# A change to a kernel

A Trainium2 kernel in raw Bass. Each change is traced through the code before it is run; then its result is given, and at the end why.

## The inputs

From the reference program:

~~~python
D_MODEL = 1024
BATCH = 1
SEQ = 256
DEPTH = 2
N_MIXERS = 2
CONV_WIDTH = 3
HEAD_DIM = 64
N_Q_HEADS = D_MODEL // HEAD_DIM
N_KV_HEADS = 4
GROUP = N_Q_HEADS // N_KV_HEADS
WINDOW = 128
BLOCK = 128
D_FF = ((8 * D_MODEL // 3 + 255) // 256) * 256
QKV_WIDTH = (N_Q_HEADS + 2 * N_KV_HEADS) * HEAD_DIM
N_CONV_LAYERS = (DEPTH + 1) // 2
N_ATTN_LAYERS = DEPTH // 2
EPS = 1e-6
DEPTH_2 = 1
N_HEADS = 8
HEAD_DIM_2 = D_MODEL // N_HEADS
ATTN_WIDTH = N_HEADS * HEAD_DIM_2
ROT_DIM = HEAD_DIM_2 // 4
ROPE_THETA = 500000.0
MOBA_BLOCK = 256
MOBA_TOPK = 3
Q_CHUNK = 32
LRU_WIDTH = D_MODEL
LRU_BLOCKS = 4
LRU_BLOCK_WIDTH = LRU_WIDTH // LRU_BLOCKS
CONV_WIDTH_2 = 4
LRU_C = 8.0
D_FF_2 = 4 * D_MODEL
NORM_EPS = 1e-6
MASK_VALUE = -1e30
SPLITS = (ATTN_WIDTH, 2 * ATTN_WIDTH, 3 * ATTN_WIDTH,
          3 * ATTN_WIDTH + LRU_WIDTH, 3 * ATTN_WIDTH + 2 * LRU_WIDTH,
          3 * ATTN_WIDTH + 2 * LRU_WIDTH + D_MODEL)
IN_COLS = 3 * ATTN_WIDTH + 2 * LRU_WIDTH + 2 * D_MODEL
def setup_inputs(seed=0):
    out = dict(first_inputs(seed))
    for name, value in second_inputs(seed + 1).items():
        if name != "x":
            out[name + "_2"] = value
    return out
def setup_inputs(seed=0):
    import zlib
    import numpy as np
    out = dict(_drawn_inputs(seed))
    spreads = {}
    factors = {'attn_q_gain': 5.0,
     'attn_k_gain': 4.958,
     'attn_sinks': 27.234,
     'conv_b_2': 3.382,
     'b_rg_a_2': 58.897,
     'b_rg_i_2': 33.669,
     'mlp_post_norm_2': 2.728}
    for name, (base, spread) in spreads.items():
        noise = np.random.default_rng([zlib.crc32(name.encode()), seed]).standard_normal(out[name].shape)
        drawn = base * np.exp(spread * noise) if base else spread * noise
        out[name] = jnp.asarray(drawn.astype(out[name].dtype))
    for name, factor in factors.items():
        out[name] = (out[name] * factor).astype(out[name].dtype)
    return out
~~~

## The kernel

This version passes the check below. Parts that the changes do not touch are left out, as marked.

~~~python
from contextlib import ExitStack
import concourse.bass as bass
from concourse import mybir
import numpy as np
F32 = mybir.dt.float32
F32R = mybir.dt.float32r
ACT = mybir.ActivationFunctionType
ALU = mybir.AluOpType
AX = mybir.AxisListType
P = 128
TOK = 256
D = 1024
KT = D // P
WARMING = 5
EPS = 1e-6
# ... lines 16 to 22 left out
PIECE = 8 * P
# ... lines 24 to 31 left out
B0, T0 = {}, {}
_b = _t = 0
for _name, _n in BODIES:
    B0[_name], T0[_name] = _b, _t
# ... lines 36 to 57 left out
def vec_columns():
    at, out = 0, {}
# ... lines 60 to 68 left out
PAIRS1 = HEADS1 // 2
# ... lines 70 to 72 left out
def build(nc, bias_in_dram, x_in, stream, vecs_in, sinks_in, cons_in, out):
    with ExitStack() as ctx:
        sb = lambda n, s, d=F32: ctx.enter_context(nc.sbuf_tensor(n, s, d))
        sem = lambda n: ctx.enter_context(nc.semaphore(n))
        raw = sb("raw", [P, 4, 2 * PIECE])
        whi = sb("whi", [P, 4, 8, P], F32R)
        wlo = sb("wlo", [P, 4, 8, P], F32R)
        x = sb("x", [P, KT, TOK])
        xa = sb("xa", [P, KT, 2, TOK], F32R)
        xb = sb("xb", [P, KT, 2, TOK], F32R)
        spill = sb("spill", [P, 4, TOK])
        z = sb("z", [P, 4, TOK])
        act1 = sb("act1", [P, 2, TOK])
        gate = sb("gate", [P, 2, TOK])
        sq = sb("sq", [P, 2, TOK])
        ssum = sb("ssum", [P, TOK])
        lnms = sb("lnms", [P, TOK])
        rbc = sb("rbc", [P, TOK])
# ... lines 91 to 97 stand in the diff
        nlam8 = sb("nlam8", [P, KT])
        rtmp = sb("rtmp", [ROWS, 2, TOK])
        rcos = sb("rcos", [P, TOK])
        rsin = sb("rsin", [ROWS, TOK])
        upsq = sb("upsq", [P, 4, TOK])
        scratch = sb("scratch", [P, 1])
        lntok = sb("lntok", [P, 4])
        rtok = sb("rtok", [P, 4])
# ... lines 106 to 112 stand in the diff
        mt = region.enter_context(nc.sbuf_tensor("mt", [P, 2, D], F32))
        gb = region.enter_context(nc.sbuf_tensor("gb", [P, D], F32))
        diag = region.enter_context(nc.sbuf_tensor("diag", [P, 2, P], F32))
        msum = region.enter_context(nc.sbuf_tensor("msum", [P, 2, 2], F32))
# ... lines 117 to 121 left out
        u = region0.enter_context(nc.sbuf_tensor("u", [P, KT, TOK + 2], F32))
        cv = region0.enter_context(nc.sbuf_tensor("cv", [P, KT, TOK], F32))
        region0.close()
        region1 = ExitStack()
        sb1 = lambda n, s: region1.enter_context(nc.sbuf_tensor(n, s, F32))
        qkv = sb1("qkv", [P, 12, TOK])
# ... lines 128 to 139 stand in the diff
        sb2 = lambda n, s: region2.enter_context(nc.sbuf_tensor(n, s, F32))
        q2 = sb2("q2", [P, HEADS2, TOK])
        k2 = sb2("k2", [P, HEADS2, TOK])
        vtok2 = sb2("vtok2", [P, 2, D])
        xl = sb2("xl", [P, KT, TOK + 3])
        xc = sb2("xc", [P, KT, TOK])
        rr = sb2("rr", [P, KT, TOK])
        g2 = sb2("g2", [P, KT, TOK])
        ga = sb2("ga", [P, KT, TOK])
        gl = sb2("gl", [P, KT, TOK])
        sc2 = sb2("sc2", [P, 2, 3 * P])
        pr2 = sb2("pr2", [P, 2, 3 * P])
        pt2 = sb2("pt2", [P, 2, 3 * P])
        region2.close()
        mix = q2
# ... lines 155 to 160 stand in the diff
        ones_in = sem("ones_in")
        vecs_loaded = sem("vecs_loaded")
        x_loaded = [sem(f"x_loaded{i}") for i in range(4)]
        first_raw = [[sem(f"first_raw{i}_{c}") for c in range(2)] for i in range(1, 4)]
# ... lines 165 to 169 left out
        lo_ready = sem("lo_ready")
        piece_done = sem("piece_done")
# ... lines 172 to 176 left out
        emptied = sem("emptied")
# ... lines 178 to 189 left out
        tap_ready = sem("tap_ready")
        conv_step = sem("conv_step")
        cv_ready = sem("cv_ready")
# ... lines 193 to 199 stand in the diff
        head_ln = sem("head_ln")
        head_inv = sem("head_inv")
        k_ready = sem("k_ready")
        v_turned = sem("v_turned")
        v_ready = sem("v_ready")
# ... lines 205 to 211 stand in the diff
        normed = sem("normed")
        probs = sem("probs")
# ... lines 214 to 220 stand in the diff
        lam_step = sem("lam_step")
        lam_act = sem("lam_act")
        tables_ready = sem("tables_ready")
# ... lines 224 to 308 left out
        def _(sp):
            for i in range(4):
                sp.dma_start(x[:, 2 * i:2 * i + 2, :], x_in[:, 2 * i:2 * i + 2, :]).then_inc(x_loaded[i], 16)
                for c in QUARTERS[i]:
                    at = chunk_offset(c)
                    src = stream[at:at + 2 * P * PIECE].rearrange("(p n) -> p n", p=P)
# ... lines 315 to 317 left out
            def load(b, h, offset, size, waits):
# ... lines 319 to 325 left out
                src = stream[bass.ds(offset, P * size)].rearrange("(p n) -> p n", p=P)
# ... lines 327 to 375 left out
        def _(pe):
            def blocks(slot, X, tiles, dst, first, last, at=0):
                narrow = dst[:, 0:TOK]
                for i0 in range(0, len(tiles), 2):
                    pair = [(i, tiles[i]) for i in range(i0, min(i0 + 2, len(tiles)))]
                    for i, k in pair:
                        if dst.shape[1] == 2 * TOK:
                            pe.matmul(dst, whi[:, slot, at + i, :], X[:, k, :, :], start=first and i == 0, stop=False)
                        else:
                            pe.matmul(narrow, whi[:, slot, at + i, :], X[:, k, 0, :], start=first and i == 0,
                                      stop=False)
                            pe.matmul(narrow, whi[:, slot, at + i, :], X[:, k, 1, :], start=False, stop=False)
                    for i, k in pair:
                        ins = pe.matmul(narrow, wlo[:, slot, at + i, :], X[:, k, 0, :],
                                        start=False, stop=last and i == len(tiles) - 1)
                return ins
            ring = bank[0:4]
            def acc(i, wide=False):
                return ring[i % 4][:, 0:2 * TOK if wide else TOK]
# ... lines 395 to 410 left out
            def unit(slot, X, k0, t, dst, first, last):
                cols = slice(t * P, (t + 1) * P)
# ... lines 413 to 418 left out
            def first_body(name, X, norm, split, split_at, order):
                seen = 0
                for step in order:
                    if step == "norm":
                        if norm is not None:
                            stat(norm)
                        continue
                    a, b, p = step
                    n, tile = 4 * B0[name] + p, T0[name] + p
                    if a == 0:
                        pe.wait_ge(lo_ready, n + 1)
                        if tile >= 4:
                            pe.wait_ge(emptied, tile - 3)
                    for k in range(a, b):
                        if k >= seen:
                            pe.wait_ge(split, split_at + k + 1)
                            seen = k + 1
                        ins = blocks(p, X, [k], acc(p, name in S0), k == 0, k == KT - 1, at=k)
                    if b == KT:
                        ins.then_inc(piece_done, 1)
# ... lines 439 to 470 left out
            def quarters_body():
# ... lines 472 to 474 left out
                for a, b, p in order:
# ... lines 476 to 478 left out
                    else:
                        pe.wait_ge(lo_ready, 2 * c + 2)
                    pe.wait_ge(split_lo, SPLIT["mix0"] + b)
                    ins = blocks(p, xa, range(a, b), acc(p, True), a == 0, b == KT, at=a)
                    if b == KT:
                        ins.then_inc(piece_done, 1)
# ... lines 485 to 487 left out
            pe.wait_ge(small_in, 32)
            def c_tiles():
                for i in range(8):
                    pe.wait_ge(lo_ready, 4 * B0["c"] + i + 1)
                    pe.wait_ge(emptied, T0["c"] + i - 3)
                    blocks(i % 4, xa, range(8), acc(i), True, True).then_inc(piece_done, 1)
# ... lines 494 to 499 left out
            def head_sums(t):
                j = t if t < 2 else t - 2
                pe.wait_ge(head_sq, j + 1)
                if t < 2:
                    pe.matmul(bank[ATT + t][:, 0:TOK], con("half", P), sq[:, t, :],
                              start=True, stop=True).then_inc(head_stat, 1)
                else:
                    pe.wait_ge(head_ln, 2 if t == 4 else t - 2)
                    if t >= 7:
                        pe.wait_ge(pt_ready, t - 6)
                    for tb in range(2):
                        at = HSUM + 2 * tb
                        ins = pe.matmul(bank[ATT][:, at:at + 2], sq[:, t % 2, tb * P:(tb + 1) * P],
                                        con("half", P)[:, 0:P:P // 2], start=True, stop=True)
                    ins.then_inc(head_stat, 1)
            def q_tile(t, half):
                if half == 0:
                    pe.wait_ge(lo_ready, 4 * B0["qkv"] + t + 1)
                    pe.wait_ge(emptied, T0["qkv"] + t - 1)
                ins = blocks(t % 4, xa, range(4 * half, 4 * half + 4), q_bank(t), half == 0, half == 1, at=4 * half)
                if half == 1:
                    ins.then_inc(piece_done, 1)
            first_body("qkv", xa, NORM["mix1"], split_lo, SPLIT["mix1"], STAIR)
            for half in range(2):
                q_tile(4, half)
            head_sums(0)
            head_sums(1)
# ... lines 527 to 538 stand in the diff
                pe.wait_ge(emptied, T0["qkv"] + 4 + i + 1)
                for cols, q_cols, k_cols in ((slice(0, P), slice(0, P), slice(0, P)),
                                             (slice(P, 3 * P), slice(P, 2 * P), slice(0, 2 * P))):
                    for h in range(2):
                        rows = slice(64 * h, 64 * h + 64)
                        ins = pe.matmul(bank[h][:, cols], qkv[rows, 4 + i, q_cols],
# ... lines 545 to 605 stand in the diff
            gated_down("dn1", SPLIT["hid1"])
            def scores2(i):
                h = PAIRS1 + i
                pe.wait_ge(roped, 8 + i + 1)
                if i >= 2:
                    pe.wait_ge(masked, h - 1)
                else:
                    pe.wait_ge(rg_emptied, 16)
                b = bank[ATT + i % 2]
# ... lines 615 to 617 left out
            def turn2(i):
                h = PAIRS1 + i
# ... lines 620 to 628 left out
            def values2(i):
                h = PAIRS1 + i
                pe.wait_ge(pt_ready, h + 1)
                pe.wait_ge(emptied, T0["v2"] + (2 if i < 4 else 4))
                if i >= 1:
                    pe.wait_ge(att_lo, h)
                o = bank[OUT]
                v = [vtok2[:, tb, i * HD2:(i + 1) * HD2] for tb in range(2)]
                pt = pt2[:, i % 2, :]
                pe.matmul(o[:, 0:P], v[0], pt[:, 0:P], start=True, stop=True)
                pe.matmul(o[:, P:2 * P], v[0], pt[:, P:2 * P], start=True, stop=False)
                pe.matmul(o[:, P:2 * P], v[1], pt[:, 2 * P:3 * P], start=False, stop=True).then_inc(att_out, 1)
# ... lines 641 to 648 left out
            for r in range(4, AT["ba"]):
                n = R0 + r
                pe.wait_ge(lo_ready, n + 1)
                if AT["rg"] <= r < AT["v2"]:
# ... lines 653 to 655 left out
                    if part == 0:
                        pe.wait_ge(rbc_ready, NORM["pre2"] + 1)
                        pe.wait_ge(taps, 3 * KT)
# ... lines 659 to 729 left out
        def _(act):
            def round_weights(b, p, kts=8, free=True):
# ... lines 732 to 736 left out
                src = raw[:, slot, (p % 2) * kts * P:(p % 2 + 1) * kts * P]
# ... lines 738 to 752 left out
            ring = bank[0:4]
# ... lines 754 to 837 left out
            def gated_up(name, norm, layer):
                base = 22 * layer
                def body(i):
                    for p in range(4):
# ... lines 842 to 850 left out
                        else:
                            act.wait_ge(hval_ready, base + 2 * i + p - 1)
                            act.activation(hid[:, 2 * i + p - 2, 0, :], z[:, p, :], ACT.Copy).then_inc(split_hi, 1)
                body(0)
                repeat(act, 10, lambda i: body(i + 1))
            def gated_down(name, gain, norm):
                act.preload_act_table_set(LOGS)
                for q in range(24):
# ... lines 859 to 865 left out
                    if c == 2:
                        act.wait_ge(emptied, T0[name] + 4 * g + 2 + m + 1)
# ... lines 868 to 871 left out
            def head_square(t):
                j = t if t < 2 else t - 2
                act.wait_ge(emptied, T0["qkv"] + t + 1)
                if j >= 2:
                    act.wait_ge(head_stat, j - 1)
                else:
                    act.wait_ge(sq_added, SQ0[NORM["mix1"] + 1])
                act.activation(sq[:, t % 2, :], qkv[:, t, :], ACT.Square).then_inc(head_sq, 1)
            def head_rstd(i):
                cols = slice(4 * i, 4 * i + 4)
                act.wait_ge(head_stat, 3 + i)
                act.activation(lnq[:, cols], bank[ATT][:, HSUM:HSUM + 4], ACT.Ln, scale=1.0 / HD1,
                               bias=EPS).then_inc(head_ln, 1)
                act.wait_ge(head_ln, 3 + i)
                act.activation(rq[:, cols], lnq[:, cols], ACT.Exp, scale=-0.5).then_inc(head_inv, 1)
            for t in range(6):
# ... lines 888 to 891 left out
                next_weights(4 * B0["qkv"] + t)
                if t not in (2, 3):
                    head_square(t)
                if t == 4:
                    for j in range(2):
                        act.wait_ge(head_stat, j + 1)
                        act.activation(lnk[:, j, :], bank[ATT + j][:, 0:TOK], ACT.Ln, scale=1.0 / HD1, bias=EPS)\
# ... lines 899 to 918 stand in the diff
                    act.wait_ge(att_out, i)
                for h in range(2):
                    ins = act.activation(pt1[:, h, :], bank[ATT + h][:, 0:3 * P], ACT.Copy)
# ... lines 922 to 945 stand in the diff
                act.wait_ge(negmax, h + 1)
                if i >= 2:
                    act.wait_ge(pt_turned, h - 1)
                act.activation(pr[:, s, 0:P], sc[:, s, 0:P], ACT.Exp, bias=nmx[:, s, 0:1],
                               accum_out=den[:, s, 0:1])
                act.activation(pr[:, s, P:3 * P], sc[:, s, P:3 * P], ACT.Exp, bias=nmx[:, s, 1:2],
                               accum_out=den[:, s, 1:2]).then_inc(exped, 1)
            def copy_turned(i, pt):
                h = PAIRS1 + i
# ... lines 955 to 957 left out
                act.activation(pt[:, i % 2, :], bank[STAT][:, 0:3 * P], ACT.Copy).then_inc(pt_ready, 1)
# ... lines 959 to 961 left out
            def beside(r):
                if 0 <= r - CONV_AT < 16:
                    t = (r - CONV_AT) // 2
                    if r % 2 == 0:
                        act.wait_ge(emptied, T0["x2"] + t + 1)
# ... lines 967 to 969 left out
                        act.activation(conv_acc(t), xl[:, t, 0:TOK], ACT.Identity, scale=vec("conv2", t),
                                       bias=vec("convb2", t)).then_inc(tap0, 1)
                    if r % 2 == 0 and t >= 1:
                        act.wait_ge(taps, 3 * t)
                        act.activation(xb[:, t - 1, 0, :], xc[:, t - 1, :], ACT.Copy).then_inc(xc_hi, 1)
                if r == CONV_AT + 16:
                    act.wait_ge(taps, 24)
                    act.activation(xb[:, 7, 0, :], xc[:, 7, :], ACT.Copy).then_inc(xc_hi, 1)
                for first, at in ((0, AT["q2"] + 1), (8, AT["k2"] + 1)):
                    if 0 <= r - at < 8:
                        j = first + r - at
                        src, t = ring[j % 4], j % 8
                        act.wait_ge(emptied, T0["q2" if j < 8 else "k2"] + t + 1)
# ... lines 983 to 986 left out
                        act.activation(rtmp[32:48, j % 2, :], src[0:16, 0:TOK], ACT.Copy).then_inc(rot_out, 1)
                if 0 <= r - AT["v2"] < 16:
                    t, odd = divmod(r - AT["v2"], 2)
                    if not odd:
# ... lines 991 to 996 left out
                        act.activation(rr[:, t, :], rr[:, t, :], ACT.Exp, scale=nlam8[:, t:t + 1]).then_inc(a_ready, 1)
# ... lines 998 to 1000 left out
                if r - AT["v2"] in (16, 17):
                    half = slice(0, 6) if r == AT["v2"] + 16 else slice(6, KT)
                    act.wait_ge(m_step, 6 if r == AT["v2"] + 16 else KT)
# ... lines 1004 to 1020 left out
            for r in range(AT["ba"]):
                n = R0 + r
                if AT["rg"] <= r < AT["v2"]:
# ... lines 1024 to 1026 left out
                    for m in range(4):
                        t = 4 * (part % 2) + m
                        act.activation((rr if part < 2 else ga)[:, t, :], rg_acc(part, m), ACT.Sigmoid,
                                       bias=vec("ba" if part < 2 else "bi", t)).then_inc(rg_emptied, 1)
# ... lines 1031 to 1142 left out
        def _(dve):
            def rest_weights(b, p, kts=8, free=True):
# ... lines 1145 to 1148 left out
                src = raw[:, slot, (p % 2) * kts * P:(p % 2 + 1) * kts * P]
# ... lines 1150 to 1165 left out
            ring = bank[0:4]
            def acc(i):
                return ring[i % 4][:, 0:TOK]
# ... lines 1169 to 1184 left out
            dve.memset(pt1[:], 0.0).then_inc(warm_ready, 1)
# ... lines 1186 to 1189 left out
            def first_rest(i, c):
# ... lines 1191 to 1198 left out
                else:
                    ins.then_inc(lo_ready, 2)
# ... lines 1201 to 1212 left out
            def decay_constant(q):
# ... lines 1214 to 1219 left out
                if q == 2:
                    dve.wait_ge(lam_act, 1)
                    dve.tensor_scalar(L[2], L[1], 1.0, None, ALU.add).then_inc(lam_step, 1)
                    dve.wait_ge(lam_step, 3)
                    dve.tensor_scalar(L[4], L[2], -1.0, 1e-30, ALU.add, ALU.max).then_inc(lam_step, 1)
                    dve.wait_ge(lam_step, 4)
                    dve.reciprocal(L[0], L[4]).then_inc(lam_step, 1)
                if q == 4:
# ... lines 1228 to 1231 left out
                    dve.scalar_tensor_tensor(out=L[4], in0=L[2], scalar=1.0, in1=L[4], op0=ALU.is_equal,
                                             op1=ALU.add).then_inc(lam_step, 1)
                    dve.wait_ge(lam_step, 7)
                    dve.tensor_tensor(L[4], L[4], L[1], ALU.mult).then_inc(lam_step, 1)
                    dve.wait_ge(lam_step, 8)
                    dve.scalar_tensor_tensor(out=L[3], in0=L[5], scalar=0.0, in1=L[4], op0=ALU.max,
                                             op1=ALU.add).then_inc(lam_step, 1)
# ... lines 1239 to 1247 stand in the diff
                sum_tile(S0["bx"] + 4 * i + p, p, z[:, p, :])
                if i == 0 and p < 2:
                    rest_weights(B0["bx"] + i + 1, p)
                    if p == 1:
                        rms(0)
                        scale_sum(T0["bx"], SCALED["bx"], 0)
                        scale_sum(T0["bx"] + 1, SCALED["bx"], 1)
                else:
                    scale_sum(T0["bx"] + 4 * i + p, SCALED["bx"], p)
                    rest_weights(B0["bx"] + i + 1, p)
            def conv_taps(t0):
                for tap in (1, 2):
                    for t in (t0, t0 + 1):
# ... lines 1261 to 1264 left out
                        dve.scalar_tensor_tensor(out=cv[:, t, :], in0=u[:, t, tap:TOK + tap],
                                                 scalar=vec("conv", 8 * tap + t), in1=cv[:, t, :],
                                                 op0=ALU.mult, op1=ALU.add).then_inc(conv_step, 1)
# ... lines 1268 to 1272 left out
            def split_lo_z(t):
                dve.wait_ge(split_hi, SPLIT["cy"] + t + 1)
                dve.tensor_tensor(xb[:, t, 1, :], z[:, t % 4, :], xb[:, t, 0, :].bitcast(F32), ALU.subtract)\
                   .then_inc(split_lo, 1)
            for t in range(8):
# ... lines 1278 to 1280 left out
                dve.wait_ge(piece_done, 4 * B0["c"] + t + 1)
                dve.tensor_tensor(z[:, t % 4, :], acc(t), cv[:, t, :], ALU.mult).then_inc(emptied, 1)
                next_weights(4 * B0["c"] + t)
                split_lo_z(t)
                if t == 1:
# ... lines 1286 to 1292 stand in the diff
                    next_weights(4 * B0[name] + t)
                    norm_lo(t, gain, split_at)
            def gated_up(name, norm, layer):
                base = 22 * layer
                split_at = SPLIT["hid0"] if layer == 0 else SPLIT["hid1"]
                def body(i):
                    for p in range(4):
                        tile = T0[name] + 4 * i + p
# ... lines 1301 to 1307 left out
                        else:
                            dve.wait_ge(emptied, tile + 1)
# ... lines 1310 to 1337 left out
            def scale_head(t):
                dve.wait_ge(piece_done, 4 * B0["qkv"] + t + 1)
                dve.tensor_tensor(qkv[:, t, :], q_bank(t), rbc[:], ALU.mult).then_inc(emptied, 1)
            rms(NORM["mix1"])
            for t in range(5):
                scale_head(t)
                next_weights(4 * B0["qkv"] + t)
            for j in range(2):
                dve.wait_ge(head_inv, j + 1)
                dve.wait_ge(kgain_ready, 1)
                dve.scalar_tensor_tensor(out=qkv[:, j, :], in0=qkv[:, j, :], scalar=kgain[:], in1=kinv[:, j, :],
# ... lines 1349 to 1355 stand in the diff
                dve.wait_ge(head_inv, 3 + i)
                for b in range(2):
# ... lines 1358 to 1392 stand in the diff
            dve.memset(rtmp[:], 0.0)
            dve.memset(xl[:, :, 0:3], 0.0).then_inc(pad2_ready, 1)
            def mask2(i):
                s, h = i % 2, PAIRS1 + i
                dve.wait_ge(scores, h + 1)
                if i >= 2:
                    dve.wait_ge(exped, h - 1)
                dve.scalar_tensor_tensor(out=sc2[:, s, :], in0=bank[ATT + s][:, 0:3 * P], scalar=HD2 ** -0.5,
                                         in1=con("mask", 3 * P), op0=ALU.mult, op1=ALU.add).then_inc(masked, 1)
                dve.wait_ge(masked, h + 1)
                dve.tensor_reduce(mx[:, s, 0:1], sc2[:, s, 0:P], AX.X, ALU.max)
                dve.tensor_reduce(mx[:, s, 1:2], sc2[:, s, P:3 * P], AX.X, ALU.max).then_inc(maxed, 1)
                dve.wait_ge(maxed, h + 1)
                dve.tensor_scalar(nmx[:, s, :], mx[:, s, :], -1.0, None, ALU.mult).then_inc(negmax, 1)
            def normalise2(i):
# ... lines 1408 to 1414 stand in the diff
            def xc_split(t):
                dve.wait_ge(xc_hi, t + 1)
                dve.tensor_tensor(xb[:, t, 1, :], xc[:, t, :], xb[:, t, 0, :].bitcast(F32), ALU.subtract)\
                   .then_inc(xc_lo, 1)
            def beside(r):
                if 0 <= r - CONV_AT < 17:
# ... lines 1421 to 1423 left out
                    for j in ((2, 3) if odd else (1,)):
                        if t == KT:
# ... lines 1426 to 1430 left out
                        dve.scalar_tensor_tensor(out=xc[:, t, :] if j == 3 else conv_acc(t),
                                                 in0=xl[:, t, j:j + TOK], scalar=vec("conv2", 8 * j + t),
                                                 in1=conv_acc(t), op0=ALU.mult, op1=ALU.add).then_inc(taps, 1)
                if 0 <= r - AT["v2"] - 2 < 16 and (r - AT["v2"]) % 2 == 0:
                    t = (r - AT["v2"] - 2) // 2
                    dve.wait_ge(a2_ready, t + 1)
                    dve.scalar_tensor_tensor(out=xl[:, t, 0:TOK], in0=sq[:, t % 2, :], scalar=1.0,
                                             in1=gate[:, t % 2, :], op0=ALU.add, op1=ALU.mult).then_inc(m_step, 1)
# ... lines 1439 to 1448 left out
                if head_of(r - 5) is not None:
                    i = head_of(r - 5)
                    dve.wait_ge(att_hi, PAIRS1 + i + 1)
                    dve.tensor_tensor(xb[:, i, 1, :], bank[OUT][:, 0:TOK], xb[:, i, 0, :].bitcast(F32),
                                      ALU.subtract).then_inc(att_lo, 1)
            for r in range(AT["ba"]):
# ... lines 1455 to 1458 left out
                elif name == "v2":
                    j, p = divmod(r - AT["v2"], 4)
                    if p == 3:
                        dve.wait_ge(piece_done, n + 1)
                        dve.wait_ge(rtok_ready, 1)
                        for t in range(2):
                            dve.tensor_scalar(vtok2[:, t, 512 * j:512 * (j + 1)], ring[2 * j + t][:, :],
                                              rtok[:, 2 * t:2 * t + 1], None, ALU.mult).then_inc(emptied, 1)
# ... lines 1467 to 1560 left out
            for t in range(2):
                gained_half(1, t)
                dve.wait_ge(minv_ready, t + 1)
                dve.tensor_scalar(diag[:, t, :], con("ident", P), minv[:, t:t + 1], None, ALU.mult)\
                   .then_inc(diag_ready, 1)
                if t == 0:
                    for half in range(2):
                        tiles = slice(4 * half, 4 * half + 4)
                        dve.wait_ge(turned_out, half + 1)
                        dve.tensor_tensor(x[:, tiles, 0:P], bank[half][:, :].rearrange("p (a b) -> p a b", a=4),
                                          x[:, tiles, 0:P], ALU.add).then_inc(final, 1)
# ... lines 1572 to 1575 left out
        def _(pool):
            def add_square(t, norm):
                if 1 <= t < (7 if norm in LATE else 8):
                    pool.wait_ge(squared, 8 * norm + t + 1)
                    if t == 1:
                        if norm > 0:
                            pool.wait_ge(stat_ready, norm)
                        pool.tensor_tensor(ssum[:], sq[:, 0, :], sq[:, 1, :], ALU.add).then_inc(sq_added, 1)
                    else:
                        pool.wait_ge(sq_added, SQ0[norm] + t - 1)
                        pool.tensor_tensor(ssum[:], ssum[:], sq[:, t % 2, :], ALU.add).then_inc(sq_added, 1)
# ... lines 1587 to 1589 left out
            def down(name, norm):
                for t in range(KT):
                    if t % 2 == 0:
                        for s in (t, t + 1):
                            pool.wait_ge(emptied, T0[name] + 2 * t + s - t + 1)
                            pool.tensor_tensor(x[:, s, :], x[:, s, :], z[:, s - t, :], ALU.add).then_inc(pre_added, 1)
# ... lines 1596 to 1621 left out
                    scaled_conv(2 * i - 4)
            scaled_conv(4)
            scaled_conv(6)
# ... lines 1625 to 1647 stand in the diff
            def rope(j):
                src, t = (q2, j) if j < 8 else (k2, j - 8)
                rows = src[0:ROWS, t, :]
# ... lines 1651 to 1653 left out
                pool.tensor_tensor(rows, rows, rtmp[:, j % 2, :], ALU.add).then_inc(roped, 1)
            pool.wait_ge(rbc_ready, NORM["pre2"] + 1)
            pool.tensor_copy(rcos[:], rbc[:]).then_inc(tables_ready, 1)
            pool.tensor_tensor(rsin[:], con("sin", TOK, ROWS), rbc[0:ROWS, :], ALU.mult)
            pool.wait_ge(tables_ready, 1)
            pool.tensor_tensor(rcos[0:ROWS, :], rcos[0:ROWS, :], con("cos", TOK, ROWS), ALU.mult)\
# ... lines 1660 to 1662 left out
            pool.wait_ge(xc_lo, KT)
# ... lines 1664 to 1676 left out
            for t in range(KT):
                pool.wait_ge(emptied, T0["bl"] + t + 1)
                pool.tensor_tensor(z[:, t % 4, :], z[:, t % 4, :], ga[:, t, :], ALU.add).then_inc(merged, 1)
            add_squares(NORM["post2"])
            add_squares(NORM["mpre"])
            def up_lo(i):
                for p in range(4):
                    pool.wait_ge(upsq_ready, 4 * i + p + 1)
                    pool.wait_ge(split_hi, SPLIT["hid2"] + 4 * i + p + 1)
                    pool.tensor_tensor(hid[:, 4 * i + p, 1, :], upsq[:, p, :], hid[:, 4 * i + p, 0, :].bitcast(F32),
                                       ALU.subtract).then_inc(split_lo, 1)
# ... lines 1688 to 1693 left out
def _stream(w):
    out = []
    def columns(m, cols, rows=slice(0, D)):
        out.append(_chunk(m, rows, cols))
    def cols(start):
# ... lines 1699 to 1717 left out
    qkv = w["attn_w_qkv"][0]
# ... lines 1719 to 1721 left out
    wo = w["attn_w_o"][0][order]
# ... lines 1723 to 1767 left out
    before = np.where(k > q, q + P - k, BIG)
# ... lines 1769 to 1804 left out
~~~

## The check

Each version is built for the chip and then run in the instruction-level simulator with its race detector on. The run must end, and the outputs must be finite and agree with the reference within bounds. A version can fail by a data race, a semaphore race, a deadlock, NaN or inf, wrong values, a read of memory that it has not written, or a refusal by the build. The simulator fills memory that was never written with NaN and refuses most reads of bytes that still belong to an earlier tile.

## Change 1, to the kernel above

~~~diff
--- before.py
+++ after.py
@@ -91,7 +91,6 @@
         vecs = sb("vecs", [P, NVEC])
         cons = sb("cons", [P, NCON])
         sinks = sb("sinks", [P, 4 * PAIRS1])
-        nsinks = sb("nsinks", [P, 4 * PAIRS1])
         kgain = sb("kgain", [P, 1])
         lamb = sb("lamb", [P, 6, KT])
         lam8 = sb("lam8", [P, KT])
@@ -106,7 +105,6 @@
         mx = sb("mx", [P, 2, 4])
         nmx = sb("nmx", [P, 2, 4])
         den = sb("den", [P, 2, 4])
-        esink = sb("esink", [P, 2, 4])
         rden = sb("rden", [P, 2, 4])
         region = ExitStack()
         hid = region.enter_context(nc.sbuf_tensor("hid", [P, 32, 2, TOK], F32R))
@@ -128,12 +126,12 @@
         lnk = sb1("lnk", [P, 2, TOK])
         kinv = sb1("kinv", [P, 2, TOK])
         vtok = sb1("vtok", [P, 2, TOK])
-        sc1 = sb1("sc1", [P, 2, 2, 3 * P])
-        pr1 = sb1("pr1", [P, 2, 2, 3 * P])
+        sc1 = sb1("sc1", [P, 2, 2, 3 * P + 2])
+        pr1 = sb1("pr1", [P, 2, 2, 3 * P + 2])
         pt1 = sb1("pt1", [P, 2, 3 * P])
         lnq = sb1("lnq", [P, 32])
         rq = sb1("rq", [P, 32])
-        sb1("unused1", [P, 22 * 2 * TOK - (12 + 2 + 2 + 2) * TOK - 2 * 2 * 2 * 384 - 2 * 384 - 64])
+        sb1("unused1", [P, 22 * 2 * TOK - (12 + 2 + 2 + 2) * TOK - 2 * 2 * 2 * 386 - 2 * 384 - 64])
         bias = sb1("bias", [P, HEADS1, 3 * P])
         region1.close()
         region2 = ExitStack()
@@ -155,6 +153,9 @@
         bank = [ctx.enter_context(nc.psum_tensor(f"bank{i}", [P, 512], F32)) for i in range(8)]
         STAT, ATT, OUT = 4, 5, 7
         HSUM = 3 * P
+        SPAN1 = (slice(0, P + 1), slice(P + 1, 3 * P + 2))
+        KEYS1 = (slice(0, P), slice(P + 1, 3 * P + 1))
+        SINK1 = slice(P, 3 * P + 2, 2 * P + 1)
         con = lambda name, n, rows=P: cons[0:rows, CON[name]:CON[name] + n]
         vec = lambda name, i: vecs[:, VEC[name] + i:VEC[name] + i + 1]
         small_in = sem("small_in")
@@ -193,7 +194,7 @@
         silu_ready = sem("silu_ready")
         gate_ready = sem("gate_ready")
         kgain_ready = sem("kgain_ready")
-        nsinks_ready = sem("nsinks_ready")
+        sink_ready = sem("sink_ready")
         bias_in = sem("bias_in")
         head_sq = sem("head_sq")
         head_stat = sem("head_stat")
@@ -205,7 +206,6 @@
         scores = sem("scores")
         masked = sem("masked")
         maxed = sem("maxed")
-        nmx_ready = sem("nmx_ready")
         negmax = sem("negmax")
         exped = sem("exped")
         den_step = sem("den_step")
@@ -214,7 +214,7 @@
         pt_turned = sem("pt_turned")
         pt_ready = sem("pt_ready")
         att_out = sem("att_out")
-        att_copied = sem("att_copied")
+        normed_last = sem("normed_last")
         att_hi = sem("att_hi")
         att_lo = sem("att_lo")
         pad2_ready = sem("pad2_ready")
@@ -527,12 +527,13 @@
             for half in range(2):
                 q_tile(5, half)
             head_sums(4)
-            pe.wait_ge(emptied, T0["qkv"] + 4)
-            for f in range(2):
-                for tb in range(2):
-                    ins = pe.transpose(bank[OUT][:, (2 * tb + f) * P:(2 * tb + f + 1) * P],
-                                       qkv[:, 2 + f, tb * P:(tb + 1) * P], con("ident", P))
-            ins.then_inc(v_turned, 1)
+            def turn_values():
+                pe.wait_ge(emptied, T0["qkv"] + 4)
+                for f in range(2):
+                    for tb in range(2):
+                        ins = pe.transpose(bank[OUT][:, (2 * tb + f) * P:(2 * tb + f + 1) * P],
+                                           qkv[:, 2 + f, tb * P:(tb + 1) * P], con("ident", P))
+                ins.then_inc(v_turned, 1)
             def scores1(i):
                 if i >= 1:
                     pe.wait_ge(masked, i)
@@ -545,61 +546,86 @@
                                         qkv[rows, i // 4, k_cols], start=True, stop=True)
                 ins.then_inc(scores, 1)
             def turn1(i):
-                pe.wait_ge(normed, i + 1)
+                if i < PAIRS1 - 1:
+                    pe.wait_ge(normed, i + 1)
+                else:
+                    pe.wait_ge(normed_last, 1)
                 if i >= 1:
                     pe.wait_ge(pt_ready, i)
                 for h in range(2):
                     for j in range(3):
-                        ins = pe.transpose(bank[ATT + h][:, j * P:(j + 1) * P], pr1[:, i % 2, h, j * P:(j + 1) * P],
+                        at = j * P + min(j, 1)
+                        ins = pe.transpose(bank[ATT + h][:, j * P:(j + 1) * P], pr1[:, i % 2, h, at:at + P],
                                            con("ident", P))
                 ins.then_inc(pt_turned, 1)
             def values1(i):
                 pe.wait_ge(pt_ready, i + 1)
                 if i == 0:
                     pe.wait_ge(v_ready, 1)
-                if i >= 2:
-                    pe.wait_ge(att_copied, i - 1)
-                for h in range(2):
-                    o = bank[STAT if i % 2 == 0 else OUT][64 * h:64 * h + 64, :]
-                    g = 2 * (i // 4) + h
-                    v = [vtok[:, tb, g * 64:g * 64 + 64] for tb in range(2)]
-                    pt = pt1[:, h, :]
-                    pe.matmul(o[:, 0:P], v[0], pt[:, 0:P], start=True, stop=True)
-                    pe.matmul(o[:, P:2 * P], v[0], pt[:, P:2 * P], start=True, stop=False)
-                    ins = pe.matmul(o[:, P:2 * P], v[1], pt[:, 2 * P:3 * P], start=False, stop=True)
+                if i >= 1:
+                    pe.wait_ge(att_lo, i)
+                for j, (cols, tb) in enumerate(((slice(0, P), 0), (slice(P, 2 * P), 0), (slice(P, 2 * P), 1))):
+                    for h in range(2):
+                        g = 2 * (i // 4) + h
+                        ins = pe.matmul(bank[STAT][64 * h:64 * h + 64, cols], vtok[:, tb, g * 64:g * 64 + 64],
+                                        pt1[:, h, j * P:(j + 1) * P], start=tb == 0, stop=j != 1)
                 ins.then_inc(att_out, 1)
+            WO_FIRST = (bank[2], bank[3], bank[OUT], bank[1])
+            def wo_blocks(a, b, *pieces):
+                for p in pieces:
+                    if a == 0:
+                        pe.wait_ge(lo_ready, 4 * B0["wo"] + p + 1)
+                        if p < 2:
+                            pe.wait_ge(emptied, T0["qkv"] + 11 + p)
+                        elif p == 2:
+                            pe.wait_ge(v_ready, 1)
+                        else:
+                            pe.wait_ge(masked, PAIRS1)
+                    pe.wait_ge(att_lo, b)
+                    ins = blocks(p, xb, range(a, b), WO_FIRST[p][:, 0:TOK], a == 0, b == KT, at=a)
+                    if b == KT:
+                        ins.then_inc(piece_done, 1)
             pe.wait_ge(k_ready, 2)
-            for s in range(PAIRS1 + 1):
-                if s < PAIRS1:
-                    scores1(s)
-                if s < 6:
-                    q_tile(s + 6, 0)
-                if s == 6:
-                    ring = bank[2:4] + bank[0:2]
-                    pe.wait_ge(emptied, T0["qkv"] + 11)
-                    first_body("wo", xb, None, att_lo, 0, [(0, 4, 0)])
-                if s == 7:
-                    first_body("wo", xb, None, att_lo, 0, [(4, 5, 0), (4, 5, 1)])
-                if s == 8:
-                    pe.wait_ge(masked, PAIRS1)
-                    first_body("wo", xb, None, att_lo, 0, [(0, 6, 2), (0, 1, 3)])
-                if s < 7:
-                    head_sums(s + 5)
-                if s >= 1:
-                    turn1(s - 1)
-                if s < 6:
-                    q_tile(s + 6, 1)
-                if s == 6:
-                    pe.wait_ge(emptied, T0["qkv"] + 12)
-                    first_body("wo", xb, None, att_lo, 0, [(0, 4, 1)])
-                if s == 7:
-                    first_body("wo", xb, None, att_lo, 0, [(5, 6, 0), (5, 6, 1)])
-                if s == 8:
-                    first_body("wo", xb, None, att_lo, 0, [(1, 4, 3)])
-                if s >= 1:
-                    values1(s - 1)
-            first_body("wo", xb, None, att_lo, 0, [(6, 7, 0), (6, 7, 1), (6, 7, 2), (4, 5, 3)]
-                       + [(7, 8, 0), (7, 8, 1), (7, 8, 2), (5, 8, 3)])
+            scores1(0)
+            turn_values()
+            q_tile(6, 0)
+            head_sums(5)
+            q_tile(6, 1)
+            scores1(1)
+            q_tile(7, 0)
+            q_tile(7, 1)
+            head_sums(6)
+            for s in range(5):
+                turn1(s)
+                if s < 4:
+                    q_tile(s + 8, 0)
+                else:
+                    wo_blocks(0, 4, 0)
+                values1(s)
+                scores1(s + 2)
+                if s < 4:
+                    q_tile(s + 8, 1)
+                else:
+                    wo_blocks(0, 4, 1)
+                head_sums(s + 7)
+            turn1(5)
+            wo_blocks(4, 5, 0, 1)
+            wo_blocks(0, 1, 2)
+            values1(5)
+            scores1(7)
+            wo_blocks(1, 5, 2)
+            turn1(6)
+            wo_blocks(0, 3, 3)
+            values1(6)
+            wo_blocks(3, 5, 3)
+            wo_blocks(5, 6, 0, 1, 2)
+            turn1(7)
+            wo_blocks(5, 6, 3)
+            wo_blocks(6, 7, 0, 1)
+            values1(7)
+            wo_blocks(6, 7, 2, 3)
+            wo_blocks(7, 8, 0, 1, 2, 3)
+            ring = bank[2:4] + bank[0:2]
             rest("wo", xb)
             first_body("up1", xa, NORM["ffn1"], split_lo, SPLIT["ffn1"], STAIR)
             rest("up1", xa)
@@ -899,20 +925,17 @@
                            .then_inc(head_ln, 1)
                         act.wait_ge(head_ln, j + 1)
                         act.activation(kinv[:, j, :], lnk[:, j, :], ACT.Exp, scale=-0.5).then_inc(head_inv, 1)
-            act.wait_ge(v_turned, 1)
-            act.activation(vtok[:].rearrange("p a b -> p (a b)"), bank[OUT][:, :], ACT.Copy).then_inc(v_ready, 1)
             def exps1(i):
                 s = i % 2
                 if i >= 2:
                     act.wait_ge(pt_turned, i - 1)
                 act.wait_ge(negmax, i + 1)
                 for b in range(2):
-                    cols = slice(0, P) if b == 0 else slice(P, 3 * P)
                     for h in range(2):
                         j = 2 * b + h
-                        act.activation(pr1[:, s, h, cols], sc1[:, s, h, cols], ACT.Exp, bias=nmx[:, s, j:j + 1],
-                                       accum_out=den[:, s, j:j + 1])
-                act.activation(esink[:, s, :], mx[:, s, :], ACT.Exp).then_inc(exped, 1)
+                        ins = act.activation(pr1[:, s, h, SPAN1[b]], sc1[:, s, h, SPAN1[b]], ACT.Exp,
+                                             bias=nmx[:, s, j:j + 1], accum_out=den[:, s, j:j + 1])
+                ins.then_inc(exped, 1)
             def copy_turned1(i):
                 act.wait_ge(pt_turned, i + 1)
                 if i >= 1:
@@ -922,24 +945,24 @@
                 ins.then_inc(pt_ready, 1)
             def copy_out1(i):
                 act.wait_ge(att_out, i + 1)
-                if i >= 2:
-                    act.wait_ge(att_lo, i - 1)
-                act.activation(z[:, i % 2, :], bank[STAT if i % 2 == 0 else OUT][:, 0:TOK], ACT.Copy)\
-                   .then_inc(att_copied, 1)
-                act.wait_ge(att_copied, i + 1)
-                act.activation(xb[:, i, 0, :], z[:, i % 2, :], ACT.Copy).then_inc(att_hi, 1)
-            for s in range(PAIRS1 + 2):
-                if s >= 2:
-                    copy_out1(s - 2)
-                if 1 <= s <= PAIRS1:
+                act.activation(xb[:, i, 0, :], bank[STAT][:, 0:TOK], ACT.Copy).then_inc(att_hi, 1)
+            def copy_values():
+                act.wait_ge(v_turned, 1)
+                act.activation(vtok[:].rearrange("p a b -> p (a b)"), bank[OUT][:, :], ACT.Copy).then_inc(v_ready, 1)
+            for s in range(PAIRS1 + 1):
+                if s >= 1:
                     copy_turned1(s - 1)
+                if s < PAIRS1:
+                    exps1(s)
                 if s < 7:
                     head_rstd(s + 1)
-                if s < PAIRS1:
-                    exps1(s)
                 if s < 6:
+                    head_square(s + 6)
                     next_weights(4 * B0["qkv"] + s + 6)
-                    head_square(s + 6)
+                if s == 0:
+                    copy_values()
+                if s >= 1:
+                    copy_out1(s - 1)
             ring = bank[2:4] + bank[0:2]
             def exps(i, sc, pr):
                 h, s = PAIRS1 + i, i % 2
@@ -1239,9 +1262,6 @@
                     dve.wait_ge(lam_step, 9)
                     dve.tensor_scalar(lam8[:], L[3], 8.0, None, ALU.mult)
                     dve.tensor_scalar(nlam8[:], L[3], -8.0, None, ALU.mult).then_inc(lam_step, 1)
-                if q == 5:
-                    dve.wait_ge(small_in, 32)
-                    dve.tensor_scalar(nsinks[:], sinks[:], -1.0, None, ALU.mult).then_inc(nsinks_ready, 1)
             def bx_step(i, p):
                 if i >= 1:
                     dve.wait_ge(u_ready, 2 * i)
@@ -1286,7 +1306,8 @@
                     conv_taps(6)
             def add_residual(n, t, tile):
                 dve.wait_ge(piece_done, n + 1)
-                dve.tensor_tensor(x[:, t, :], acc(tile), x[:, t, :], ALU.add).then_inc(emptied, 1)
+                src = bank[OUT][:, 0:TOK] if n == 4 * B0["wo"] + 2 else acc(tile)
+                dve.tensor_tensor(x[:, t, :], src, x[:, t, :], ALU.add).then_inc(emptied, 1)
             def residual_part(name, gain, split_at):
                 for t in range(8):
                     add_residual(4 * B0[name] + t, t, T0[name] + t)
@@ -1349,7 +1370,6 @@
                                          op0=ALU.mult, op1=ALU.mult).then_inc(k_ready, 1)
             scale_head(5)
             dve.wait_ge(bias_in, 16)
-            dve.wait_ge(nsinks_ready, 1)
             def mask1(i):
                 s = i % 2
                 dve.wait_ge(scores, i + 1)
@@ -1358,35 +1378,43 @@
                     cols = slice(0, P) if b == 0 else slice(P, 3 * P)
                     for h in range(2):
                         j = 4 * i + 2 * b + h
-                        ins = dve.scalar_tensor_tensor(out=sc1[:, s, h, cols], in0=bank[h][:, cols],
+                        ins = dve.scalar_tensor_tensor(out=sc1[:, s, h, KEYS1[b]], in0=bank[h][:, cols],
                                                        scalar=rq[:, j:j + 1], in1=bias[:, 2 * i + h, cols],
                                                        op0=ALU.mult, op1=ALU.add)
                 ins.then_inc(masked, 1)
                 dve.wait_ge(masked, i + 1)
-                dve.tensor_reduce(mx[:, s, 0:2], sc1[:, s, :, 0:P], AX.X, ALU.max)
-                dve.tensor_reduce(mx[:, s, 2:4], sc1[:, s, :, P:3 * P], AX.X, ALU.max).then_inc(maxed, 1)
-                dve.wait_ge(maxed, i + 1)
-                dve.scalar_tensor_tensor(out=nmx[:, s, :], in0=mx[:, s, :], scalar=-1.0,
-                                         in1=nsinks[:, 4 * i:4 * i + 4], op0=ALU.mult, op1=ALU.min)\
-                   .then_inc(nmx_ready, 1)
-                dve.wait_ge(nmx_ready, i + 1)
-                dve.tensor_tensor(mx[:, s, :], nmx[:, s, :], sinks[:, 4 * i:4 * i + 4], ALU.add).then_inc(negmax, 1)
+                dve.wait_ge(sink_ready, i + 1)
+                dve.tensor_reduce(nmx[:, s, 0:2], sc1[:, s, :, SPAN1[0]], AX.X, ALU.max, negate=True)
+                dve.tensor_reduce(nmx[:, s, 2:4], sc1[:, s, :, SPAN1[1]], AX.X, ALU.max, negate=True)\
+                   .then_inc(negmax, 1)
             def denominators(i):
-                s = i % 2
                 dve.wait_ge(exped, i + 1)
-                dve.tensor_tensor(den[:, s, :], den[:, s, :], esink[:, s, :], ALU.add).then_inc(den_step, 1)
-                dve.wait_ge(den_step, 2 * i + 1)
-                dve.reciprocal(rden[:, s, :], den[:, s, :]).then_inc(den_step, 1)
+                dve.reciprocal(rden[:, i % 2, :], den[:, i % 2, :]).then_inc(den_step, 1)
+            def out_lo(i):
+                dve.wait_ge(att_hi, i + 1)
+                dve.tensor_tensor(xb[:, i, 1, :], bank[STAT][:, 0:TOK], xb[:, i, 0, :].bitcast(F32), ALU.subtract)\
+                   .then_inc(att_lo, 1)
             for s in range(PAIRS1):
                 if s >= 1:
                     denominators(s - 1)
                 mask1(s)
+                if s >= 2:
+                    out_lo(s - 2)
+                if s < 6:
+                    scale_head(s + 6)
                 if s < 7:
                     next_weights(4 * B0["qkv"] + s + 5)
-                if s < 6:
-                    scale_head(s + 6)
             denominators(PAIRS1 - 1)
-            ring = bank[2:4] + bank[0:2]
+            dve.wait_ge(den_step, PAIRS1)
+            for b in range(2):
+                for h in range(2):
+                    j, s = 2 * b + h, (PAIRS1 - 1) % 2
+                    ins = dve.tensor_scalar(pr1[:, s, h, KEYS1[b]], pr1[:, s, h, KEYS1[b]], rden[:, s, j:j + 1], None,
+                                            ALU.mult)
+            ins.then_inc(normed_last, 1)
+            out_lo(PAIRS1 - 2)
+            out_lo(PAIRS1 - 1)
+            ring = [bank[2], bank[3], bank[OUT], bank[1]]
             residual_part("wo", "ffn1", SPLIT["ffn1"])
             gated_up("up1", NORM["ffn1"], 1)
             gated_down("dn1", "pre2", SPLIT["pre2"])
@@ -1408,7 +1436,7 @@
                 s, h = i % 2, PAIRS1 + i
                 dve.wait_ge(exped, h + 1)
                 dve.reciprocal(rden[:, s, :], den[:, s, :]).then_inc(den_step, 1)
-                dve.wait_ge(den_step, 2 * PAIRS1 + i + 1)
+                dve.wait_ge(den_step, PAIRS1 + i + 1)
                 dve.tensor_scalar(pr2[:, s, 0:P], pr2[:, s, 0:P], rden[:, s, 0:1], None, ALU.mult)
                 dve.tensor_scalar(pr2[:, s, P:3 * P], pr2[:, s, P:3 * P], rden[:, s, 1:2], None, ALU.mult)\
                    .then_inc(probs, 1)
@@ -1625,23 +1653,25 @@
             add_squares(NORM["ffn0"])
             gates("up0", NORM["ffn0"], 0)
             down("dn0", NORM["mix1"])
-            def attention_lo(i):
-                pool.wait_ge(att_hi, i + 1)
-                pool.tensor_tensor(xb[:, i, 1, :], z[:, i % 2, :], xb[:, i, 0, :].bitcast(F32), ALU.subtract)\
-                    .then_inc(att_lo, 1)
-            for i in range(PAIRS1 + 1):
-                if i < PAIRS1:
-                    s = i % 2
-                    pool.wait_ge(exped, i + 1)
-                    pool.wait_ge(den_step, 2 * i + 2)
-                    for b in range(2):
-                        cols, n = (slice(0, P), P) if b == 0 else (slice(P, 3 * P), 2 * P)
-                        ins = pool.tensor_tensor(pr1[:, s, :, cols], pr1[:, s, :, cols],
-                                                 rden[:, s, 2 * b:2 * b + 2].unsqueeze(2).to_broadcast([P, 2, n]),
-                                                 ALU.mult)
-                    ins.then_inc(normed, 1)
-                if i >= 1:
-                    attention_lo(i - 1)
+            def place_sinks(i):
+                pool.tensor_copy(sc1[:, i % 2, :, SINK1],
+                                 sinks[:, 4 * i:4 * i + 4].rearrange("p (b h) -> p h b", b=2)).then_inc(sink_ready, 1)
+            pool.wait_ge(small_in, 32)
+            pool.wait_ge(piece_done, 4 * B0["qkv"])
+            place_sinks(0)
+            place_sinks(1)
+            for i in range(PAIRS1 - 1):
+                s = i % 2
+                pool.wait_ge(exped, i + 1)
+                if i + 2 < PAIRS1:
+                    place_sinks(i + 2)
+                pool.wait_ge(den_step, i + 1)
+                for b in range(2):
+                    n = (b + 1) * P
+                    ins = pool.tensor_tensor(pr1[:, s, :, KEYS1[b]], pr1[:, s, :, KEYS1[b]],
+                                             rden[:, s, 2 * b:2 * b + 2].unsqueeze(2).to_broadcast([P, 2, n]),
+                                             ALU.mult)
+                ins.then_inc(normed, 1)
             add_squares(NORM["ffn1"])
             gates("up1", NORM["ffn1"], 1)
             down("dn1", NORM["pre2"])
~~~

### Trace

1. The hunks in order.
- Declarations: `nsinks` and `esink` are dropped. `sc1` and `pr1` rows grow to 386, and `unused1` shrinks to match. `SPAN1`, `KEYS1` and `SINK1` are new.
- Semaphores: `nsinks_ready`, `nmx_ready` and `att_copied` go; `sink_ready` and `normed_last` come. `maxed` stays declared.
- PE: `turn_values` moves after `scores1(0)`. `turn1` reads shifted columns. `values1` uses only `bank[STAT]`. `wo_blocks` puts piece 2 in `bank[OUT]`. The schedule is rewritten.
- ACT: `exps1` runs over spans, `copy_out1` reads PSUM directly, and the loop is reordered.
- DVE: `nsinks` is removed, and `add_residual` takes a special source. `mask1` uses negated reduces, `denominators` is shortened, `out_lo` moves here, and pair 7 is normalised here. `ring` becomes `[bank[2], bank[3], bank[OUT], bank[1]]`. `normalise2` has a new `den_step` count.
- Pool: `place_sinks` is added, `attention_lo` is removed, and normalisation stops at pair 6.

2. Layout. Each of `sc1` and `pr1` is 2\*2\*386 = 1544 words, 3088 together, which equals `2 * 2 * 2 * 386`. The filler is 11264 - 4608 - 3088 - 768 - 64 = 2736, which is positive, so `bias` keeps its offset. `SINK1` picks 128 and 385. `KEYS1` is 0:128 and 129:385, and `SPAN1` is 0:129 and 129:386. `turn1` starts at 0, 129 and 257. These agree.

3. Who writes the sink columns? `place_sinks(i)` copies `sinks[:, 4*i:4*i+4]`, viewed as p h b, which matches j = 2b + h. It waits for `small_in` 32 and for every piece before qkv, so PE has finished with the `hid` bytes below. For i+2 it waits `exped` i+1, after ACT has read that slot. DVE reads after `dve.wait_ge(sink_ready, i + 1)`. The operands are fp32 in SBUF on Pool. The arithmetic also holds: the negated maximum includes the sink, and `accum_out` adds its exponential.

4. PSUM sharing in the attention loop.
- `bank[STAT]`: `values1(i)` waits `att_lo` i. ACT reads after `att_out`, and DVE reads after `att_hi`. No two engines overlap there.
- `bank[ATT]`: `head_sums(s+7)` waits `pt_ready` s+1. `head_rstd(2)` follows `copy_turned1(0)` on ACT, so it is behind `turn1(0)`. `head_sums(6)` waits `head_ln` 4, so `turn1(0)` is behind `head_rstd(1)`'s read.
- `bank[OUT]` piece 2 waits `v_ready`, and `bank[1]` piece 3 waits `masked` 8.
- The two halves of `values1` lie in different quadrants. The Trainium skill's PSUM page says `first_mm` clears a bank only on the quadrants written, so the interleaved groups do not disturb each other.

5. Does the new order lock inside the loop? Take s = 2. `turn1(2)` needs `normed` 3, so `exped` 3, so `mask1(2)`. That needs `scores1(2)`, issued at s = 0, and `head_rstd(2)`, fed by `head_sums(6)`. `values1(2)` needs `att_lo` 2, from `out_lo(1)`, which is after `mask1(3)`; `scores1(3)` was issued at s = 1. At the end `turn1(7)` waits `normed_last`, which needs `exped` 8 and `den_step` 8, now one increment per pair. `out_lo(6)` comes after that normalisation, and `values1(6)` does not need it. `values1(7)` needs `att_lo` 7, which `out_lo(6)` gives. The printed lines progress. `head_rstd(0)` lies in left-out lines.

6. Are the buffers reused safely? `exps1(i)` overwrites `pr1` after `pt_turned` i-1. `denominators(i)` overwrites `rden` after `exped` i+1, which is behind `turn1(i-2)` and so behind `normed` i-1. Pair 7 uses slot 1; Pool's last pair, 6, uses slot 0. These are ordered.

7. DVE's new `ring`. PE's `rest("wo", xb)` runs after `ring = bank[2:4] + bank[0:2]`, so wo tile 6 goes to `bank[0]`. DVE's `acc(tile)` now gives `ring[2]` = `bank[OUT]` for tile 6; the first-body use of `acc(p)` on PE against `acc(tile)` on DVE implies that `T0["wo"]` is a multiple of 4. The special case covers only n = 4\*B0["wo"] + 2. Tile 6 would therefore add stale piece 2 to x: finite, and not a race, because `piece_done` orders that old write. It is a wrong-value fault, if the run reaches a comparison.

8. Removed blocks and the waits that go with them. `den_step` dropped from 16 to 8 in the first layer, and `normalise2` was changed to `PAIRS1 + i + 1`. `negmax` and `exped` still get one per pair, so by the second layer they stand at 8. `normed` is short by one at 7; no printed wait of the second layer uses it. What of `maxed`?

9. The old `mask1` ended its reduces with `.then_inc(maxed, 1)`, giving 8 increments over pairs 0 to 7. The new `mask1` ends with `.then_inc(negmax, 1)` and never touches `maxed`. The second layer's `mask2` is unchanged: `s, h = i % 2, PAIRS1 + i`; its second reduce does `.then_inc(maxed, 1)`, then `dve.wait_ge(maxed, h + 1)`. For i = 0, h = 8, so the wait is for 9. Before the change the count was exactly 8 + 1 = 9. Now it is 0 + 1 = 1. The later increments come from later `mask2` calls, which sit behind this wait on the same queue. No other printed line increments `maxed`, and the old exact balance shows no spare source. DVE stops there for ever; `negmax` stays at 8, so ACT's `exps(0)`, waiting for 9, stops too, and PE and Pool follow.

10. Weighing. Two faults are found. The stale `bank[OUT]` read of tile 6 comes earlier in time but makes finite wrong numbers, which are seen when outputs are compared. The `maxed` wait is unsatisfiable on every schedule and prevents the run from ending, so no comparison is reached. No race was found ahead of it. The forecast is a hang in the second layer's first `mask2`.

Verdict before the run: it deadlocks (chance of passing: 2 in 100).

### Result

The version failed with a data race.

~~~text
PsumBankConflict: PSUM bank conflict (core 0): PE WRITE(bank5) and the earlier Activation READ(bank5) both use PSUM bank 5, partitions 0-31, and nothing orders them: the earlier instruction is Activation instruction #380 and engine PE is only synchronized with Activation instructions through #379.
Prior Instruction I-6861 : ACT Activation wait:S[head_stat]>=10 out=[dt.float32@lnq_set+28:[[32, 128], [1, 4]]] in=[dt.float32@bank5_set+384:[[512, 128], [1, 4]], 0.000001, 0.015625, 0] func=ActivationFunctionType.Ln  update:S[head_ln]++1
Current Instruction I-2444 :  PE Matmult wait:S[pt_ready]>=6 out=[dt.float32@bank5_set:[[512, 128], [1, 128]]] in=[dt.float32@cons_set+256:[[1280, 128], [1, 128]], dt.float32@pr1_set:[[1544, 128], [1, 128]]] start_tensor_calc=True stop_tensor_calc=True is_transpose=True tile_size=(128, 128) tile_position=(0, 0) 
~~~

## Trying a fix

The PE write is `turn1(6)`: it waits `pt_ready` 6 and transposes `pr1` slot 0 into bank 5. The earlier ACT read is `head_rstd(7)`: `head_stat` 10, `lnq` column 28. The reordered ACT loop runs `exps1(6)` before that read, so `normed` 7, reached through `exped` 7, does not cover it. Earlier turns are covered because `head_sums(s+6)` waits for `head_rstd(s+1)`; no `head_sums(12)` covers pair 6. The repair must supply `head_ln` 10 (two plus eight). A PE wait there keeps the new ACT order. `turn1(7)` follows it, so no other turn needs a wait. Steps 7 and 9 hold too, and the race hid them: DVE's ring must match PE's for tile 6, and `mask2` must count `maxed` from zero.

~~~diff
--- before.py
+++ after.py
@@ -615,4 +615,5 @@
             scores1(7)
             wo_blocks(1, 5, 2)
+            pe.wait_ge(head_ln, PAIRS1 + 2)
             turn1(6)
             wo_blocks(0, 3, 3)
@@ -1415,5 +1416,5 @@
             out_lo(PAIRS1 - 2)
             out_lo(PAIRS1 - 1)
-            ring = [bank[2], bank[3], bank[OUT], bank[1]]
+            ring = bank[2:4] + bank[0:2]
             residual_part("wo", "ffn1", SPLIT["ffn1"])
             gated_up("up1", NORM["ffn1"], 1)
@@ -1431,5 +1432,5 @@
                 dve.tensor_reduce(mx[:, s, 0:1], sc2[:, s, 0:P], AX.X, ALU.max)
                 dve.tensor_reduce(mx[:, s, 1:2], sc2[:, s, P:3 * P], AX.X, ALU.max).then_inc(maxed, 1)
-                dve.wait_ge(maxed, h + 1)
+                dve.wait_ge(maxed, i + 1)
                 dve.tensor_scalar(nmx[:, s, :], mx[:, s, :], -1.0, None, ALU.mult).then_inc(negmax, 1)
             def normalise2(i):
~~~

`head_rstd(7)` needs `head_sums(11)` and `exps1(6)`, both fed by work issued before `turn1(6)`, so the added wait cannot lock, and it orders the bank 5 read. Piece 2 still reads `bank[OUT]` through the special case, while tile 6 returns to `bank[0]`. `maxed` reaches 1 at the first `mask2`. The remaining risk is a further fault in the rewritten end of the attention schedule or in left-out lines; passing is more likely than not. Chance of passing: 80 in 100.

The patched version read memory that it had not written, or went out of bounds.

~~~text
RuntimeError: Attempt to read data for sbuf tensor mx (id: 34) accessed memory that's partially uninitialized
~~~

### A second try, on top of the first

The bank conflict and the hang are gone; the first try fell short by keeping a read that they hid. The message names `mx`, partly unwritten. In `mask2` the two reduces write columns 0:1 and 1:2 of `mx[:, s, :]`, but the `tensor_scalar` into `nmx[:, s, :]` reads all four. Before the change, `mask1` filled all four columns of both slots for its two heads and two spans, so the second layer read old but written values in 2:4. The change made `mask1` reduce straight into `nmx`, and no printed line now writes those columns. The repair must confine the negation to the two columns that `exps` uses, 0:1 and 1:2. Clearing `mx` would only feed unused values. The four-wide `den` read in `normalise2` stays safe: `exps1` wrote all of it.

~~~diff
--- before.py
+++ after.py
@@ -1433,5 +1433,5 @@
                 dve.tensor_reduce(mx[:, s, 1:2], sc2[:, s, P:3 * P], AX.X, ALU.max).then_inc(maxed, 1)
                 dve.wait_ge(maxed, i + 1)
-                dve.tensor_scalar(nmx[:, s, :], mx[:, s, :], -1.0, None, ALU.mult).then_inc(negmax, 1)
+                dve.tensor_scalar(nmx[:, s, 0:2], mx[:, s, 0:2], -1.0, None, ALU.mult).then_inc(negmax, 1)
             def normalise2(i):
                 s, h = i % 2, PAIRS1 + i
~~~

Both columns of `mx` that are read now come from the two reduces just before, behind the `maxed` wait, and `exps` takes only these two from `nmx`. Counts and layout are unchanged. `den` and `rden` keep four written columns per slot. What remains is a fault later in the second layer or a wrong value that no run has yet compared, such as the ring or sink handling; both agree on recount, so a pass is likely. Chance of passing: 87 in 100.

The patched version passed the check.

The simulator run confirms the patched version as a whole; it was not run on a chip. The wait for `head_ln` 10 cures the bank conflict; it holds `turn1(6)` only until the `Ln` read of bank 5 in `head_rstd(7)` is done, and the `Exp` after it may still overlap. Putting `head_rstd` back before `exps1` on ACT is another place. No run tested a hunk of the first try alone. "The bank conflict and the hang are gone": no run had shown a hang. The ring mend rests on left-out `rest`, so it is a likely one.

## Why change 1 failed

The rule is in the message and in the Trainium skill's PSUM page: two engines in one bank and quadrant collide even at disjoint columns, with an error and wrong data. The kernel before the change called `head_rstd(s + 1)` before `exps1(s)`, so `exped` 7 covered the read as well.

On a chip the result is at risk whenever the two overlap in time; how often they would was not measured.

The second fault has its own rule, which is the check's: an operand that a VectorE instruction such as this `tensor_scalar` reads must be written over its whole width, also in columns whose result nobody uses. Here `exps` takes only columns 0 and 1 of `nmx`, so the unwritten columns of `mx` could not have reached its output. The four-wide negation in `mask2` had leaned on the first layer's writes.

The trace in hindsight. Step 4 went wrong. For `bank[ATT]` it tested only the first trips ("`turn1(0)` is behind `head_rstd(1)`'s read") and took the pattern to hold to the end. The last call that gives cover, `head_sums(11)`, waits for `head_ln` 9, one short of `head_rstd(7)`. Reading trip s = 6 of ACT's loop, the last that calls `head_rstd`, would have shown it. Step 10's "No race was found ahead of it" fell with it.

Step 8 asked what the removed blocks did for semaphores only. Asking who still writes `mx` would have shown the partly unwritten read in `mask2`.

The `maxed` arithmetic of steps 8 and 9 holds on the printed lines: a later hang, which no run reached. The tile 6 mismatch of step 7 is likely real too, and no run tested it either. The patched version has neither fault.

To carry over. When a change reorders two calls on one engine's queue, recheck every wait that relied on the later call's semaphore to cover the earlier one, and run the last trip, where a loop's covering call may no longer be issued. When a change removes a write, look for every later read of that buffer, at its full width.
